# A change to a kernel

A Trainium2 kernel in raw Bass. Each change is traced through the code before it is run; then its result is given, and at the end why.

## The inputs

From the reference program:

~~~python
D_MODEL = 1024
BATCH = 1
SEQ = 512
DEPTH = 1
DEC_BATCH = 8
DEC_SEQ = 1
PAST_LEN = 4096
PAGE_SIZE = 128
D_RNN = D_MODEL
RG_BLOCKS = 16
RG_BW = D_RNN // RG_BLOCKS
CONV_W = 4
RG_C = 8.0
GLA_HEADS = 4
GLA_DK = D_MODEL // 2
GLA_DV = D_MODEL
GLA_DKH = GLA_DK // GLA_HEADS
GLA_DVH = GLA_DV // GLA_HEADS
GLA_RANK = 16
GLA_TAU = 16.0
GLA_CHUNK = 64
N_GROUPS = 4
EXP_PER_GROUP = 8
N_EXPERTS = N_GROUPS * EXP_PER_GROUP
D_EXPERT = 512
TOP_K = 2
MOE_BLOCK = 128
ALPHA = (2.0 * DEPTH) ** 0.25
BETA = (8.0 * DEPTH) ** -0.25
LN_EPS = 1e-5
RMS_EPS = 1e-6
N_IN = 2 * D_RNN + 2 * GLA_DK + 2 * GLA_DV + GLA_RANK + 2 * D_MODEL
kernel_name = 'hawk_gla_hiermoe_deepnorm_adaln_step'
F32 = jnp.float32
~~~

The reference program's inputs, by name, type and shape:

~~~text
x_prompt: float32 [1, 512, 1024]
x_sample: float32 [8, 1, 1024]
state_conv: float32 [1, 8, 3, 1024]
state_rglru: float32 [1, 8, 1024]
state_gla: float32 [1, 8, 4, 128, 256]
c_prompt: float32 [1, 1024]
c_sample: float32 [8, 1024]
w_mod: float32 [1, 1024, 6144]
b_mod: float32 [1, 6144]
w_in: float32 [1, 1024, 7184]
b_in: float32 [1, 7184]
conv_w: float32 [1, 4, 1024]
conv_b: float32 [1, 1024]
rg_wa: float32 [1, 16, 64, 64]
rg_ba: float32 [1, 1024]
rg_wx: float32 [1, 16, 64, 64]
rg_bx: float32 [1, 1024]
rg_lambda: float32 [1, 1024]
gla_wa2: float32 [1, 16, 512]
gla_ba: float32 [1, 512]
gla_norm_g: float32 [1, 256]
p_a: float32 [1, 1024, 1024]
p_b: float32 [1, 1024, 1024]
w_o: float32 [1, 1024, 1024]
ln1_g: float32 [1, 1024]
ln1_b: float32 [1, 1024]
w_grp: float32 [1, 1024, 4]
b_grp: float32 [1, 4]
w_exp: float32 [1, 1024, 32]
b_exp: float32 [1, 32]
we_gate: float32 [1, 32, 1024, 512]
we_up: float32 [1, 32, 1024, 512]
we_down: float32 [1, 32, 512, 1024]
ln2_g: float32 [1, 1024]
ln2_b: float32 [1, 1024]
~~~

## The kernel

This version passes the check below. Parts that the changes do not touch are left out, as marked.

~~~python
from contextlib import ExitStack
import concourse.bass as bass
from concourse import mybir
F32 = mybir.dt.float32
I32 = mybir.dt.int32
ACT = mybir.ActivationFunctionType
ALU = mybir.AluOpType
AX = mybir.AxisListType.X
P = 128
D = 1024
KD = D // P
T = 512
NS = 8
NT = T + NS
HALF = NT // 2
TILES = 5
ORDER = (4, 0, 1, 2, 3)
CONV = 4
HEADS = 4
DKH = 128
DVH = 256
CH = 64
NCH = T // CH
RANK = 16
TAU = 16.0
NG = 4
EPG = 8
NE = NG * EPG
DE = 512
CAP = 64
PAIRS = 2 * NT
NBLK = 48
TW = NBLK + 2
SPLITS = 9
OOB = 1 << 20
ALPHA = 2.0 ** 0.25
LN_EPS = 1e-5
RMS_EPS = 1e-6
BIG = 1e30
WT = KD * 512
R_C = 0
R_CONVST = 9
R_H0 = 33
R_CONVW = 41
R_CONVB = 45
R_BA = 46
R_BX = 47
R_LAM = 48
R_BIN = 49
R_MISC = 56
ROWS = 57
EARLY_MOD = 4
LATE_MOD = {("rx", 1): 4, ("rx", 3): 5, ("ry", 1): 6, ("ry", 3): 7, ("rx", 5): 8, ("rx", 7): 9, ("ry", 5): 10, ("ry", 7): 11}
def plan_jobs():
    jobs = [("pack", 0), ("xt", 0), ("xt", 1)]
    for m in range(3):
        jobs += [("mod", m), ("xt", m + 2)]
    jobs += [("mod", 3), ("modT", 0)]
    for g in range(2):
        for c in range(4 * g, 4 * g + 4):
            jobs.append(("rx", c))
            if c % 2:
                jobs.append(("mod", LATE_MOD[("rx", c)]))
        for c in range(4 * g, 4 * g + 4):
            jobs += [("ry", c), ("ra", c), ("ri", c)]
            if c % 2:
                jobs.append(("mod", LATE_MOD[("ry", c)]))
    jobs += [("qk", c) for c in range(8)] + [("al", 0)] + [("la", c) for c in range(HEADS)]
    for c in range(8):
        jobs.append(("v", c))
        if c:
            jobs.append(("vt", c - 1))
    jobs.append(("vt", 7))
    jobs += [("kt", i) for i in range(4)]
    for n in range(NCH):
        jobs += [("ds", n), ("gg", n), ("os", n)]
    for c in range(4):
        jobs += [("ga", c), ("ss", c)]
    jobs += [("pa", c) for c in range(4)]
    for a, b, g in (("ga", "pa", 1), ("gb", "pb", 0), ("gb", "pb", 1)):
        jobs += [(a, c) for c in range(4 * g, 4 * g + 4)] + [(b, c) for c in range(4 * g, 4 * g + 4)]
    jobs += [("rlT", 0), ("hlT", 0)]
    for p in range(TILES):
        jobs.append(("wo", ORDER[p]))
        if p >= 1:
            jobs += [("ht", ORDER[p - 1]), ("lg", ORDER[p - 1])]
    jobs += [("ht", ORDER[4]), ("lg", ORDER[4]), ("rk", 0), ("plan", 0), ("table", 0)]
    return jobs
JOBS = plan_jobs()
INDEX = {job: n for n, job in enumerate(JOBS)}
WTILES = ([("w_mod", m * 512) for m in range(EARLY_MOD)]
          + [("w_in", c) for c in (0, 1024, 512, 1536, 2048, 2560, 3072, 3584, 4096, 4608)]
          + [("w_in", 5136), ("p_a", 0), ("w_in", 5136 + 512), ("p_a", 512)]
          + [("w_in", 6160), ("p_b", 0), ("w_in", 6160 + 512), ("p_b", 512)]
          + [("w_o", 0), ("w_o", 512)])
MOD_TILES = EARLY_MOD
def ring_slot(t):
    if t == len(WTILES) - 1:
        return 2
    return t % 3 if t < MOD_TILES else (t + 1) % 2
def ring_plan():
    last, turns, plan = {}, {}, []
    for t in range(len(WTILES)):
        s = ring_slot(t)
        turns[s] = turns.get(s, 0) + 1
        plan.append((s, last.get(s), turns[s]))
        last[s] = t
    return plan
RING = ring_plan()
def build(nc, t, outs):
    (y_prompt, y_sample, new_conv_p, new_rg_p, new_gla_p, new_conv_s, new_rg_s, new_gla_s) = outs
    hf_dram = nc.dram_tensor("hf_scratch", (NT, D), F32, kind="Internal").ap()
    mod_dram = nc.dram_tensor("mod_scratch", (9, 6 * D), F32, kind="Internal").ap()
    vs_dram = nc.dram_tensor("v_scratch", (NS, D), F32, kind="Internal").ap()
    pair_dram = nc.dram_tensor("pair_scratch", (PAIRS, D), F32, kind="Internal").ap()
    with ExitStack() as ctx:
        def sem(name):
            return ctx.enter_context(nc.semaphore(name))
        MEM = 53100
        mem = ctx.enter_context(nc.sbuf_tensor("mem", [P, MEM], F32))
        ps = ctx.enter_context(nc.psum_tensor("ps", [P, 8, 512], F32))
        def area(at, *shape):
            n = 1
            for s in shape:
                n *= s
            v = mem[:, at:at + n]
            if len(shape) == 2:
                v = v.rearrange("p (a b) -> p a b", b=shape[1])
            if len(shape) == 3:
                v = v.rearrange("p (a b c) -> p a b c", b=shape[1], c=shape[2])
            return v
        ring = [area(s * WT, KD, 512) for s in range(6)]
        B = 3 * WT
        hT = area(B, KD, NT)
        O = area(B + 4160, KD, NT)
        TB = B + 8320
        xn = [area(TB + 1024 * j, D) for j in range(2)]
        packrows = area(TB + 2048, D)
        v_tok = area(2 * WT, 4, D)
        bd = [area(2 * WT + 1024 * j, KD, P) for j in range(2)]
        x_tok = area(6 * WT, TILES, D)
        mod_sb = area(6 * WT + 5120, 6 * D)
        G = area(6 * WT + 5120, KD, NT)
        A0 = 6 * WT + 5120 + 6144
        A = area(A0, KD, NT)
        Q = area(A0 + 4160, KD, NT)
        mod_w = area(A0 + 4160, KD, 512)
        Z0 = A0 + 8320
        Z = area(Z0, KD, NT)
        L = area(Z0, HEADS, NT)
        K2 = area(Z0 + 2080, HEADS, NT)
        EX = area(TB, HEADS, NT)
# ... lines 153 to 157 left out
        S = [area(Z0, HEADS, DVH), area(Z0 + 1040, HEADS, DVH)]
# ... lines 159 to 179 left out
        def keep(*shape):
            n = 1
            for s in shape:
                n *= s
            v = area(small[0], *shape)
            small[0] += n
            assert small[0] <= MEM, small[0]
            return v
        ident = keep(P)
        ones = keep(P)
# ... lines 190 to 216 left out
        def rtmp(*shape):
            n = 1
            for s in shape:
                n *= s
            v = area(rt[0], *shape)
            rt[0] += n
            assert rt[0] <= TB + 3968
            return v
        LG = rtmp(TILES, NG + NE)
# ... lines 226 to 233 left out
        OH = rtmp(TILES, 2, NE)
        M = rtmp(TILES, NE)
        rank = rtmp(TILES, NE)
        before = rtmp(TILES + 1, NE)
        cnt = rtmp(5, NE)
        hits = rtmp(NE)
        plan_f = rtmp(5)
        plan_i = rtmp(6).bitcast(I32)
        row = rtmp(2)
# ... lines 243 to 252 left out
        blk_f = rtmp(NBLK)
        iota_i = rtmp(64)
        plan = area(Z0 + 3720, 5 * NBLK + 4).bitcast(I32)
        BLK_SLOT, BLK_IN0, BLK_IN1, LD_EXPERT, LD_AFTER = (k * NBLK for k in range(5))
        N_BLK, N_LD, N_EVEN, N_ODD = (5 * NBLK + k for k in range(4))
# ... lines 258 to 260 left out
        idx = area(Z0 + 3584, TW, 2).bitcast(I32)
# ... lines 262 to 337 left out
        plan_ready = sem("plan_ready")
        named_ready = sem("named_ready")
        idx_ready = sem("idx_ready")
        blocks_ready = sem("blocks_ready")
# ... lines 342 to 367 left out
        STARTS_AT_ONE = [s for l in (xt_done, xT_ready, act_ready, tr_done, acT_ready, y_ready)
                         for s in l]
        def rows(i):
            return P if i < 4 else NS
        def slot_banks(job):
            s = 2 * (INDEX[job] % 3)
            return ps[:, s:s + 2, :]
        def two_halves(job):
            return slot_banks(job)[:, :, 0:HALF]
        def halves(v):
            return v.rearrange("p (h n) -> p h n", h=2)
        def await_job(eng, job):
            eng.wait_ge(job_done, INDEX[job] + 1)
        def freed(job):
            return slot_free[INDEX[job] % 3]
        block = ctx.enter_context(nc.Block())
        @block.sync
        def _(sp):
            sp.dma_start(x_tok[0:NS, 4, :], t["x_sample"].rearrange("b o d -> (b o) d")).then_inc(x_in, 16)
            sp.dma_start(x_tok[:, 0:4, :], t["x_prompt"][0].rearrange("(i p) d -> p i d", p=P)).then_inc(x_in, 16)
            def load_tile(n):
                name, col = WTILES[n]
                s, before, _ = RING[n]
                if before is not None:
                    sp.wait_ge(w_used, before + 1)
                sp.dma_start(ring[s], t[name][0][:, col:col + 512].rearrange("(k p) n -> p k n", p=P))\
                  .then_inc(w_in_slot[s], 16)
            def load_late_mod(m):
                if m > EARLY_MOD:
                    sp.wait_ge(job_done, INDEX[("mod", m - 1)] + 1)
                sp.dma_start(mod_w[:], t["w_mod"][0][:, m * 512:(m + 1) * 512].rearrange("(k p) n -> p k n", p=P))\
                  .then_inc(mod_w_in, 16)
# ... lines 400 to 410 left out
            def load_state(b):
                if b >= 2:
                    sp.wait_ge(st_out[b % 2], 16 * (b // 2))
                    sp.wait_ge(job_done, INDEX[("os", b - 2)] + 1)
                else:
                    sp.wait_ge(job_done, INDEX[("kt", 3)] + 1)
                    sp.wait_ge(kt_ready, 1)
                sp.dma_start(st[b % 2], t["state_gla"][0, b].rearrange("h k v -> k h v")).then_inc(st_in[b % 2], 16)
# ... lines 419 to 427 left out
            def load_v(b):
                sp.dma_start(vb.rearrange("p h w -> p (h w)"), vs_dram[b:b + 1, :].to_broadcast([P, D])).then_inc(vb_in, 16)
# ... lines 430 to 463 left out
            def load_expert(slot, m, e):
                w = t[("we_gate", "we_up", "we_down")[m]][0, bass.ds(e, 1) if not isinstance(e, int) else slice(e, e + 1)]
                to = ring[3 * slot + m]
                if m < 2:
                    sp.dma_start(to, w.rearrange("o (p k) n -> p (o k) n", p=P)).then_inc(we_in[3 * slot + m], 16)
                else:
                    sp.dma_start(to.rearrange("p k n -> p (k n)"), w.rearrange("o (p k) n -> p (o k n)", p=P))\
                      .then_inc(we_in[3 * slot + m], 16)
            def store_hf(p):
                i = ORDER[p]
                sp.wait_ge(hf_ready, p + 1)
                sp.dma_start(hf_dram[i * P:i * P + rows(i), :], hf[p % 2][0:rows(i), :]).then_inc(hf_out[p % 2], 16)
            for p in range(4):
                store_hf(p)
            sp.wait_ge(job_done, INDEX[("wo", ORDER[4])] + 1)
            load_expert(0, 0, 0)
            load_expert(0, 1, 0)
            load_expert(0, 2, 0)
            load_expert(1, 0, 1)
            store_hf(4)
            sp.wait_ge(job_done, INDEX[("lg", ORDER[4])] + 1)
            load_expert(1, 1, 1)
            sp.wait_ge(idx_ready, 1)
            for j in range(2):
                sp.wait_ge(xg_in[j], 16)
            load_expert(1, 2, 1)
            sp.wait_ge(blocks_ready, 1)
            sp.wait_ge(started, 1)
            n = sp.value_load(plan[0:1, N_LD:N_LD + 1], min_val=0, max_val=NE)
            with sp.Fori(1, NE // 2) as i:
                for j in range(2):
                    with sp.If(n > i * 2 + j):
                        e = sp.value_load(plan[0:1, bass.ds(i * 2 + (j + LD_EXPERT), 1)], min_val=0, max_val=NE - 1)
                        after = sp.value_load(plan[0:1, bass.ds(i * 2 + (j + LD_AFTER), 1)], min_val=0, max_val=NBLK)
                        for m in range(3):
                            if m != 1:
                                sp.wait_ge(gu_done if m == 0 else dn_done, after + 2)
                                sp.sem_inc(sp_turns, 1)
                            sp.wait_ge(we_in[3 * j + m], i * 16 + 16 * j)
                            load_expert(j, m, e)
            for j, at in ((0, N_EVEN), (1, N_ODD)):
                m = sp.value_load(plan[0:1, at:at + 1], min_val=0, max_val=NBLK // 2)
                sp.wait_ge(moved[j], m * 16 + 16)
                sp.sem_inc(sp_turns, 1)
            for i in ORDER:
                r = rows(i)
                sp.dma_start(yp[i][0:r], pair_dram[2 * P * i:2 * P * i + 2 * r, :].rearrange("(p k) d -> p k d", k=2))\
                  .then_inc(yp_in[i], 16)
            for p, i in enumerate(ORDER):
                sp.wait_ge(y_out_ready, p + 1)
                r = rows(i)
# ... lines 515 to 521 left out
        def _(pool):
            steps = [0]
            def link(ins):
                steps[0] += 1
                ins.then_inc(pool_step, 1)
                pool.wait_ge(pool_step, steps[0])
            link(pool.memset(packrows[0:ROWS, :], 0.0))
            pool.sem_inc(rows_clear, 1)
            link(pool.memset(ident[:], 0.0))
            link(pool.memset(ones[:], 1.0))
            link(pool.memset(maskT[:], 1.0))
            link(pool.affine_select(out=ident[:], in_=ident[:], compare_op=ALU.not_equal, fill=1.0, base=0,
                               pattern=[[-1, P]], channel_multiplier=1))
            link(pool.affine_select(out=upper[:], in_=ones[:], compare_op=ALU.is_ge, fill=0.0, base=-1,
                               pattern=[[1, P]], channel_multiplier=-1))
            link(pool.affine_select(out=sel8[0:9, :], in_=ones[0:9, :], compare_op=ALU.is_ge, fill=0.0, base=-8,
                               pattern=[[0, P]], channel_multiplier=1))
            for q in range(2):
# ... lines 540 to 585 left out
            for j in range(2):
                link(pool.memset(xg[j][0:CAP, :], 0.0))
            pool.wait_ge(idx_ready, 1)
            for j in range(2):
                pool.wait_ge(hf_out[j], 16 * (3 - j))
            def gather(j):
                pool.sem_inc(pool_turns, 1)
                pool.indirect_dma_start(xg[j][0:CAP, :], None, hf_dram,
                                        bass.IndirectOffsetOnAxis(ap=gidx[j][0:CAP, 0:1], axis=0),
                                        bounds_check=NT - 1, oob_is_err=False).then_inc(xg_in[j], 16)
            for j in range(2):
                pool.tensor_copy(gidx[j][0:CAP, :], idx[0:CAP, j, 0:1]).then_inc(gidx_copied, 1)
                pool.wait_ge(gidx_copied, j + 1)
                gather(j)
            pool.wait_ge(blocks_ready, 1)
            n = pool.value_load(plan[0:1, N_BLK:N_BLK + 1], min_val=0, max_val=NBLK)
            def column(b, c):
                return idx[0:CAP, bass.ds(b, 1), c:c + 1].rearrange("p o c -> p (o c)")
            def scatter(i, j):
                pool.wait_ge(moved[j], i * 16 + 16)
                pool.tensor_copy(sidx[j][0:CAP, :], column(i * 2 + j, 1)).then_inc(sidx_copied, 1)
                pool.wait_ge(sidx_copied, i * 2 + (j + 1))
                pool.wait_ge(y_ready[j], i * 2 + 3)
                pool.sem_inc(pool_turns, 1)
                pool.indirect_dma_start(
                    pair_dram, bass.IndirectOffsetOnAxis(ap=sidx[j][0:CAP, 0:1], axis=0),
                    yb[j][0:CAP, :], None, bounds_check=PAIRS - 1, oob_is_err=False).then_inc(moved[j], 16)
# ... lines 613 to 636 left out
        def _(sc):
            steps = [0]
            def link(ins):
                steps[0] += 1
                ins.then_inc(act_step, 1)
                sc.wait_ge(act_step, steps[0])
# ... lines 643 to 661 left out
            def root_x(i):
                sc.wait_ge(rstd_q, i + 1)
                sc.activation(mv[0:rows(i), 2:3], mv[0:rows(i), 1:2], ACT.Sqrt).then_inc(rstd_a, 1)
# ... lines 665 to 670 left out
            def copy_mod(m):
                await_job(sc, ("mod", m))
                for g in range(4):
                    ins = sc.activation(mod_sb[0:9, m * 512 + g * P:m * 512 + (g + 1) * P],
                                        slot_banks(("mod", m))[32 * g:32 * g + 9, 0, 0:P], ACT.Copy)
                    if g < 3:
                        ins.then_inc(mod_ready, 1)
                    else:
                        link(ins)
                sc.sem_inc(mod_ready, 1)
                sc.sem_inc(freed(("mod", m)), 1)
# ... lines 682 to 699 left out
            sc.activation(lam[:, 3, :], lam[:, 2, :], ACT.Ln, bias=1.0).then_inc(lam_a, 1)
            def evacuate(job, out, func, bias, ready, half_view=True):
                await_job(sc, job)
                src = two_halves(job)
                sc.activation(halves(out), src, func, bias=bias).then_inc(freed(job), 1)
                return ready
            def sqrt_step(c):
                sc.wait_ge(th_ready, c + 1)
                sc.activation(rg["sq"][c % 2], rg["th"][c % 2], ACT.Sqrt).then_inc(sqrt_ready, 1)
# ... lines 709 to 758 left out
            def copy_v(c):
                await_job(sc, ("v", c))
                if c >= 2:
                    await_job(sc, ("vt", c - 2))
                link(sc.activation(halves(vf[c % 2]), two_halves(("v", c)), ACT.Identity,
                                   bias=fp[:, c, R_BIN + 3:R_BIN + 4]))
                sc.sem_inc(freed(("v", c)), 1)
                sc.sem_inc(vf_ready, 1)
# ... lines 767 to 780 left out
            def gate(c):
                await_job(sc, ("gg", c))
                sc.activation(halves(G[:, c, :]), two_halves(("gg", c)), ACT.Silu, bias=fp[:, c, R_BIN + 4:R_BIN + 5])\
                  .then_inc(freed(("gg", c)), 1)
# ... lines 785 to 793 left out
            def square(h):
                if h >= 2:
                    await_job(sc, ("ss", h - 2))
                sc.activation(sq[h % 2], O[:, 2 * h:2 * h + 2, :], ACT.Square).then_inc(sq_ready, 1)
            def root(h):
                sc.wait_ge(var_ready, h + 1)
                sc.activation(rms[h % 2], rms[h % 2], ACT.Sqrt).then_inc(rms_ready, 1)
            def merge_gate(job, c):
                dst, row = (Z, 5) if job == "ga" else (Q, 6)
                await_job(sc, (job, c))
                link(sc.activation(halves(dst[:, c, :]), two_halves((job, c)), ACT.Sigmoid,
                                   bias=fp[:, c, R_BIN + row:R_BIN + row + 1]))
                sc.sem_inc(freed((job, c)), 1)
                sc.sem_inc(sig_ready, 1)
# ... lines 808 to 842 left out
            for p, i in enumerate(ORDER):
                for k in range(2):
                    sc.wait_ge(rstd_q, TILES + 2 * p + k + 1)
                    sc.activation(mv[0:rows(i), 2:3], mv[0:rows(i), 1:2], ACT.Sqrt).then_inc(rstd_a, 1)
                await_job(sc, ("ht", i))
                if p >= 2:
                    await_job(sc, ("lg", ORDER[p - 2]))
                v = slot_banks(("ht", i)).rearrange("p h (k n) -> p (h k) n", k=4)[:, :, 0:rows(i)]
                link(sc.activation(hfT[p % 2][:, :, 0:rows(i)], v, ACT.Copy))
                sc.sem_inc(freed(("ht", i)), 1)
# ... lines 853 to 856 left out
            sc.activation(g_m[:, 6, :], g_m[:, 5, :], ACT.Exp).then_inc(ge_a, 1)
            sc.wait_ge(blocks_ready, 1)
            sc.wait_ge(started, 1)
            sc.wait_ge(xt_done[0], 2)
# ... lines 861 to 876 left out
            def weigh(i):
                r = rows(i)
                sc.wait_ge(yp_in[i], 16)
                sc.activation(yp[i][0:r, 0, :], yp[i][0:r, 0, :], ACT.Copy, scale=wpair[0:r, i, 0:1]).then_inc(yw_ready, 1)
# ... lines 881 to 891 left out
        def _(v):
            steps = [0]
            def link(ins):
                steps[0] += 1
                ins.then_inc(dve_step, 1)
                v.wait_ge(dve_step, steps[0])
            roots = [0]
            def layer_stats(x, r, ask, answer):
                link(v.bn_stats(stats[0:r, 0, :], x[:, 0:512]))
                link(v.bn_stats(stats[0:r, 1, :], x[:, 512:1024]))
                link(v.bn_aggr(mv[0:r, 0:2], stats[0:r].rearrange("p a b -> p (a b)")))
                v.tensor_scalar_add(mv[0:r, 1:2], mv[0:r, 1:2], LN_EPS).then_inc(ask, 1)
                roots[0] += 1
                v.wait_ge(answer, roots[0])
                link(v.reciprocal(mv[0:r, 3:4], mv[0:r, 2:3]))
            def normalise(out, x, r):
                return v.tensor_scalar(out, x, mv[0:r, 0:1], mv[0:r, 3:4], ALU.subtract, ALU.mult)
# ... lines 909 to 991 left out
            def copy_vt(c):
                await_job(v, ("vt", c))
                b = slot_banks(("vt", c))
                link(v.tensor_copy(v_tok[:, :, c * P:(c + 1) * P], b[:, 0, :].rearrange("p (i n) -> p i n", i=4)))
                link(v.tensor_copy(v_samp[0:NS, c * P:(c + 1) * P], b[0:NS, 1, 0:P]))
                v.sem_inc(freed(("vt", c)), 1)
                v.sem_inc(vt_ready, 1)
# ... lines 999 to 1040 left out
            def variance(h):
                await_job(v, ("ss", h))
                link(v.tensor_scalar(halves(rms[h % 2]), two_halves(("ss", h)), 1.0 / DVH, RMS_EPS, ALU.mult, ALU.add))
                v.sem_inc(freed(("ss", h)), 1)
                v.sem_inc(var_ready, 1)
            def rescale(h):
                v.wait_ge(rms_ready, h + 1)
                link(v.reciprocal(rms[h % 2][:], rms[h % 2][:]))
                for d in range(2):
                    link(v.scalar_tensor_tensor(O[:, 2 * h + d, :], O[:, 2 * h + d, :], fp[:, 4 + d, R_MISC:R_MISC + 1],
                                                rms[h % 2][:], ALU.mult, ALU.mult))
            def gate(c):
                link(v.tensor_tensor(O[:, c, :], O[:, c, :], G[:, c, :], ALU.mult))
                v.sem_inc(yb_ready, 1)
# ... lines 1055 to 1078 left out
            def modvec(k, i):
                return bc[:, k, :] if i < 4 else mod_sb[0:NS, (2 + k) * D:(3 + k) * D]
            def add_route_bias(i):
                r = rows(i)
                await_job(v, ("lg", i))
                if i == 4:
                    v.wait_ge(iotas, 1)
                link(v.tensor_tensor(LG[0:r, i, :], slot_banks(("lg", i))[0:r, 0, 0:NG + NE], route_b[0:r, :], ALU.add))
                v.sem_inc(freed(("lg", i)), 1)
            v.wait_ge(lnp_in, 32)
            for p, i in enumerate(ORDER):
# ... lines 1090 to 1096 left out
                else:
                    await_job(v, ("wo", i))
                    link(v.tensor_tensor(uh, slot_banks(("wo", i))[0:r], modvec(0, i).rearrange("p (h n) -> p h n", h=2),
                                         ALU.mult))
                    v.sem_inc(freed(("wo", i)), 1)
# ... lines 1102 to 1107 left out
                if p >= 2:
                    v.wait_ge(hf_out[p % 2], 16 * (p // 2))
                    await_job(v, ("ht", ORDER[p - 2]))
                h = hf[p % 2][0:r, :]
                link(normalise(h, x, r))
# ... lines 1113 to 1115 left out
                if p >= 1:
                    add_route_bias(ORDER[p - 1])
            add_route_bias(ORDER[4])
            v.wait_ge(iotas, 1)
            GL = LG[:, :, 0:NG]
            EL = LG[:, :, NG:NG + NE].rearrange("p t (g e) -> p t g e", g=NG)
# ... lines 1122 to 1124 left out
            def first_of(eq, jb, low, oh, n):
                link(v.tensor_tensor(eq, eq, jb, ALU.mult))
                link(v.tensor_reduce(low, eq, AX, ALU.min))
                link(v.tensor_tensor(oh, jb, bro(low, n), ALU.is_equal))
            link(v.tensor_reduce(g_m[:, 0, :], GL, AX, ALU.max))
            link(v.tensor_tensor(g_e[:], GL, bro(g_m[:, 0, :], NG), ALU.subtract))
            v.sem_inc(ge_q, 1)
            link(v.tensor_tensor(g_eq[:], GL, bro(g_m[:, 0, :], NG), ALU.is_equal))
            link(v.tensor_tensor(g_eq[:], g_eq[:], j4b, ALU.mult))
            link(v.tensor_reduce(g_m[:, 1, :], g_eq[:], AX, ALU.min))
            link(v.tensor_tensor(g_eq[:], j4b, bro(g_m[:, 1, :], NG), ALU.is_equal))
            v.wait_ge(ge_a, 1)
            link(v.tensor_reduce(g_m[:, 2, :], g_e[:], AX, ALU.add))
            link(v.reciprocal(g_m[:, 2, :], g_m[:, 2, :]))
            mlg = ml.rearrange("p t (g e) -> p t g e", g=NG)
# ... lines 1140 to 1144 left out
            for k in range(2):
                link(v.tensor_reduce(g_m[:, 3 + k, :], ml[:], AX, ALU.max))
                link(v.tensor_tensor(e_eq[:], ml[:], bro(g_m[:, 3 + k, :], NE), ALU.is_equal))
                first_of(e_eq[:], j32b, g_m[:, 7, :], OH[:, :, k, :], NE)
# ... lines 1149 to 1154 left out
            v.wait_ge(ge_a, 2)
            link(v.tensor_scalar_add(g_m[:, 8, :], g_m[:, 6, :], 1.0))
            link(v.reciprocal(g_m[:, 8, :], g_m[:, 8, :]))
            link(v.tensor_tensor(wpair[:, :, 0], g_m[:, 8, :], g_m[:, 2, :], ALU.mult))
            link(v.tensor_tensor(wpair[:, :, 1], wpair[:, :, 0], g_m[:, 6, :], ALU.mult))
            await_job(v, ("rk", 0))
            rk = slot_banks(("rk", 0))[:, :, 0:TILES * NE].rearrange("p h (t e) -> p h t e", e=NE)
            for i in range(TILES):
                link(v.tensor_tensor(before[:, i + 1, :], before[:, i, :], rk[:, 1, i, :], ALU.add))
            link(v.tensor_tensor(rank[:], rk[:, 0], before[:, 0:TILES, :], ALU.add))
            cb = before[:, TILES, :].unsqueeze(2).to_broadcast([P, NE, SPLITS])
            link(v.tensor_tensor(many[:], cb, m64.unsqueeze(1).to_broadcast([P, NE, SPLITS]), ALU.is_gt))
            link(v.tensor_reduce(cnt[:, 0, :], many[:], AX, ALU.add))
            link(v.tensor_tensor_scan(cnt[:, 1, :], ones[:, 0:NE], cnt[:, 0, :], 0.0, ALU.mult, ALU.add))
            link(v.tensor_tensor(cnt[:, 2, :], cnt[:, 1, :], cnt[:, 0, :], ALU.subtract))
            link(v.tensor_scalar_min(cnt[:, 3, :], cnt[:, 0, :], 1.0))
            link(v.tensor_scalar(cnt[:, 3, 0:2], cnt[:, 0, 0:2], 0.0, 1.0, ALU.mult, ALU.add))
            link(v.tensor_tensor_scan(cnt[:, 4, :], ones[:, 0:NE], cnt[:, 3, :], 0.0, ALU.mult, ALU.add))
            for k, value, limit, weight in (
                    (0, cnt[:, 1, :], row[:, 0:1], cnt[:, 3, :]),
                    (3, cnt[:, 4, :], row[:, 0:1], ones[:, 0:NE]),
                    (4, cnt[:, 4, :], row[:, 1:2], cnt[:, 0, :])):
                link(v.scalar_tensor_tensor(hits[:], value, limit, weight, ALU.is_le, ALU.mult))
                link(v.tensor_reduce(plan_f[:, k:k + 1], hits[:], AX, ALU.add))
            link(v.tensor_scalar_min(plan_f[:, 3:4], plan_f[:, 3:4], float(NE - 1)))
            link(v.tensor_copy(plan_i[:, 0:1], plan_f[:, 0:1]))
            link(v.tensor_single_scalar(plan_i[:, 1:2], plan_i[:, 0:1], 1, ALU.bitwise_and))
            link(v.tensor_scalar_mul(plan_f[:, 0:1], plan_i[:, 1:2], float(3 * WT)))
            for k in range(2):
                link(v.tensor_scalar_add(plan_i[:, 2 + k:3 + k], plan_i[:, 0:1], 2 + k))
            link(v.tensor_single_scalar(plan_i[:, 4:6], plan_i[:, 2:4], 1, ALU.logical_shift_right))
            link(v.tensor_copy(plan_f[:, 1:3], plan_i[:, 4:6]))
            v.sem_inc(plan_ready, 1)
            for k in range(2):
                link(v.tensor_tensor(prod[:, :, k, :], OH[:, :, k, :], rank[:], ALU.mult))
            link(v.tensor_reduce(r1[:], prod[:], AX, ALU.add))
            for k in range(2):
                link(v.tensor_tensor(prod[:, :, k, :], OH[:, :, k, :],
                                     cnt[:, 2, :].unsqueeze(1).to_broadcast([P, TILES, NE]), ALU.mult))
            link(v.tensor_reduce(b1[:], prod[:], AX, ALU.add))
            flat = lambda a: a.rearrange("p t k -> p (t k)")
            wide = lambda a, m: flat(a).unsqueeze(2).to_broadcast([P, 2 * TILES, m])
            link(v.tensor_tensor(ge[:], wide(r1, SPLITS - 1),
                                 m64[:, 1:SPLITS].unsqueeze(1).to_broadcast([P, 2 * TILES, SPLITS - 1]), ALU.is_ge))
            link(v.tensor_reduce(flat(q1), ge[:], AX, ALU.add))
            link(v.scalar_tensor_tensor(place[:], q1[:], -float(CAP), r1[:], ALU.mult, ALU.add))
            link(v.tensor_tensor(block_no[:], b1[:], q1[:], ALU.add))
            link(v.tensor_tensor(place_oh[:], wide(place, CAP), place_no.unsqueeze(1).to_broadcast([P, 2 * TILES, CAP]),
                                 ALU.is_equal))
            link(v.tensor_tensor(block_oh[:], wide(block_no, NBLK), blk_f.unsqueeze(1).to_broadcast([P, 2 * TILES, NBLK]),
                                 ALU.is_equal))
            for m in range(2):
                link(v.tensor_tensor(named[:, :, :, m], block_oh[:], wide(names[:, m], NBLK), ALU.mult))
            v.sem_inc(named_ready, 1)
            await_job(v, ("plan", 0))
            link(v.tensor_copy(plan[0:1, 0:5 * NBLK], slot_banks(("plan", 0))[0:1, 0, 0:5 * NBLK]))
            link(v.tensor_copy(plan[0:1, N_BLK:N_BLK + 1], cnt[0:1, 1, NE - 1:NE]))
            link(v.tensor_copy(plan[0:1, N_LD:N_LD + 1], cnt[0:1, 4, NE - 1:NE]))
            for k in range(2):
                link(v.tensor_scalar_add(plan_i[0:1, k:k + 1], plan[0:1, N_BLK:N_BLK + 1], 1 - k))
            link(v.tensor_single_scalar(plan[0:1, N_EVEN:N_EVEN + 2], plan_i[0:1, 0:2], 1, ALU.logical_shift_right))
            v.sem_inc(blocks_ready, 1)
            await_job(v, ("table", 0))
            link(v.tensor_scalar_add(idx[0:CAP, 0:NBLK, :],
                                     slot_banks(("table", 0))[0:CAP, 0, 0:2 * NBLK].rearrange("p (b c) -> p b c", c=2), float(OOB)))
            link(v.tensor_scalar(idx[0:CAP, NBLK:TW, :], blk_f[0:CAP, 0:2 * (TW - NBLK)].rearrange("p (b c) -> p b c", c=2),
                                 0.0, float(OOB), ALU.mult, ALU.add))
            v.sem_inc(idx_ready, 1)
            n = v.value_load(plan[0:1, N_BLK:N_BLK + 1], min_val=0, max_val=NBLK)
            def take_result(i, j):
                v.wait_ge(dn_done, i * 2 + (j + 3))
                v.wait_ge(moved[j], i * 16 + 16)
                for q in range(2):
                    v.tensor_copy(yb[j][0:CAP, q * 512:(q + 1) * 512], ps[CAP * q:CAP * q + CAP, 4 + j, :])\
                     .then_inc(y_ready[j], 1)
            def two_blocks(i):
                for j in range(2):
                    with v.If(n > i * 2 + j):
                        v.wait_ge(sg_ready[j], i + 1)
                        v.wait_ge(tr_done[j], i + 1)
                        v.tensor_tensor(act[j][0:CAP, :], sg[j][CAP:2 * CAP, :], ps[CAP:2 * CAP, 2 + j, :], ALU.mult)\
                         .then_inc(act_ready[j], 1)
                    if j == 1:
# ... lines 1238 to 1242 left out
            two_blocks(0)
            with v.Fori(1, NBLK // 2) as i:
                two_blocks(i)
            for p, i in enumerate(ORDER):
                r = rows(i)
                x = x_tok[0:r, i, :]
# ... lines 1249 to 1263 left out
        def _(pe):
            def start(job):
                n = INDEX[job]
                if n >= 3:
                    pe.wait_ge(slot_free[n % 3], n // 3)
                return slot_banks(job)
            def done(ins):
                ins.then_inc(job_done, 1)
            tiles = [0]
            def weight_tile():
                s, _, turn = RING[tiles[0]]
                tiles[0] += 1
                pe.wait_ge(w_in_slot[s], 16 * turn)
                return ring[s]
            def tile_used():
                pe.sem_inc(w_used, 1)
            def project_half(out, h, w, col, m, src):
                for k in range(KD):
                    ins = pe.matmul(out[0:m, h, 0:HALF], w[:, k, col:col + m], src[:, k, h * HALF:(h + 1) * HALF],
                                    start=(k == 0), stop=(k == KD - 1))
                return ins
            def project(job, w, col, m, src):
                out = start(job)
                for h in range(2):
                    ins = project_half(out, h, w, col, m, src)
                done(ins)
            pe.wait_ge(pack_in, 16 * 14)
            pe.wait_ge(consts, 1)
# ... lines 1292 to 1295 left out
            def transpose_x(i):
                out = start(("xt", i))
                pe.wait_ge(xn_ready, i + 1)
                r = rows(i)
                for k in range(KD):
                    ins = pe.transpose(out[:, k // 4, (k % 4) * P:(k % 4) * P + r], xn[i % 2][0:r, k * P:(k + 1) * P],
                                       ident[0:r, 0:r])
                done(ins)
            def modulation(m, w):
                out = start(("mod", m))
                for k in range(KD + 1):
                    for g in range(4):
                        o = out[32 * g:32 * g + 9, 0, 0:P]
                        if k < KD:
                            pe.matmul(o, cs[:, k, :], w[:, k, g * P:(g + 1) * P], start=(k == 0), stop=False)
                        else:
                            ins = pe.matmul(o, ones[0:1, 0:9], mod_sb[0:1, m * 512 + g * P:m * 512 + (g + 1) * P],
                                            start=False, stop=True)
                done(ins)
            def late_modulation(job):
                if job in LATE_MOD:
                    m = LATE_MOD[job]
                    pe.wait_ge(mod_w_in, 16 * (m - EARLY_MOD + 1))
                    modulation(m, mod_w)
# ... lines 1320 to 1336 left out
            def last_of_tile(job):
                pe.wait_ge(job_done, INDEX[job] + 1)
                tile_used()
# ... lines 1340 to 1374 left out
            def v_transpose(c):
                pe.wait_ge(vf_ready, c + 1)
                out = start(("vt", c))
                for i in range(4):
                    pe.transpose(out[:, 0, i * P:(i + 1) * P], vf[c % 2][:, i * P:(i + 1) * P], ident[:])
                done(pe.transpose(out[0:NS, 1, 0:P], vf[c % 2][:, T:NT], ident[:]))
# ... lines 1381 to 1397 left out
            for n in range(NCH):
# ... lines 1399 to 1433 left out
                for hd in range(8):
                    ins = pe.matmul(out[:, 0, hd:hd + 1], st[n % 2][:, hd // 2, (hd % 2) * P:(hd % 2 + 1) * P],
                                    qs[:, hd // 2, n:n + 1], start=True, stop=True)
                done(ins)
            def squares(h):
                pe.wait_ge(sq_ready, h + 1)
                out = start(("ss", h))
                for half in range(2):
                    for d in range(2):
                        ins = pe.matmul(out[:, half, 0:HALF], ones[:], sq[h % 2][:, d, half * HALF:(half + 1) * HALF],
                                        start=(d == 0), stop=(d == 1))
                done(ins)
            for a, b, src, ready in (("ga", "pa", A, ya_ready), ("gb", "pb", O, yb_ready)):
                for g in range(2):
# ... lines 1448 to 1458 left out
            for job, src, m in (("rlT", rl, 11), ("hlT", hl, 9)):
                out = start((job, 0))
                for k in range(KD):
                    ins = pe.transpose(out[0:m, k // 4, (k % 4) * P:(k % 4 + 1) * P], src[:, k, :], ident[:])
                done(ins)
            def route(p):
                i = ORDER[p]
                r = rows(i)
                pe.wait_ge(hf_ready, p + 1)
                out = start(("ht", i))
                for k in range(KD):
                    ins = pe.transpose(out[:, k // 4, (k % 4) * P:(k % 4) * P + r], hf[p % 2][0:r, k * P:(k + 1) * P],
                                       ident[0:r, 0:r])
                done(ins)
                pe.wait_ge(hfT_ready, p + 1)
                out = start(("lg", i))
                for k in range(KD):
                    ins = pe.matmul(out[0:r, 0, 0:NG + NE], hfT[p % 2][:, k, 0:r], route_w[:, k, :],
                                    start=(k == 0), stop=(k == KD - 1))
                done(ins)
            pe.wait_ge(z_ready, KD)
            wo = [weight_tile(), weight_tile()]
            for p, i in enumerate(ORDER):
                r = rows(i)
                out = start(("wo", i))
# ... lines 1484 to 1488 left out
                                            start=(k == 0), stop=(k == KD - 1))
                for h in range(2 if i < 4 else 0):
                    for k in range(KD):
                        ins = pe.matmul(out[0:r, h, :], Z[:, k, i * P:i * P + r], wo[h][:, k, :],
                                        start=(k == 0), stop=(k == KD - 1))
                done(ins)
                if p >= 1:
                    route(p - 1)
            route(4)
            pe.wait_ge(m_ready, 1)
            out = start(("rk", 0))
            for h, w in enumerate((upper, ones)):
                pe.matmul(out[:, h, 0:4 * NE], w[:], M[:, 0:4, :].rearrange("p t e -> p (t e)"), start=True, stop=True)
                ins = pe.matmul(out[:, h, 4 * NE:5 * NE], w[0:NS, :], M[0:NS, 4, :], start=True, stop=True)
            done(ins)
            pe.wait_ge(plan_ready, 1)
            out = start(("plan", 0))
            for k in range(5):
                ins = pe.matmul(out[0:1, 0, k * NBLK:(k + 1) * NBLK], plan_f[:, k:k + 1], ident[:, 0:NBLK],
                                start=True, stop=True)
            done(ins)
            pe.wait_ge(named_ready, 1)
            out = start(("table", 0))
            for n in range(2 * TILES):
                r = rows(n // 2)
                ins = pe.matmul(out[0:CAP, 0, 0:2 * NBLK], place_oh[0:r, n, :], named[0:r, n].rearrange("p b c -> p (b c)"),
                                start=(n == 0), stop=(n == 2 * TILES - 1))
            done(ins)
            def transpose_rows(j):
                pe.sem_inc(pe_turns, 1)
                for k in range(KD):
                    ins = pe.transpose(ps[:, j, k * CAP:(k + 1) * CAP],
                                       xg[j][0:CAP, :].rearrange("s (p k) -> s k p", k=KD)[:, k, :], ident[0:CAP, 0:CAP])
                ins.then_inc(xt_done[j], 1)
            def gate_up(j, slot):
                for k in range(KD):
                    for q in range(2):
                        ins = pe.matmul(ps[CAP * q:CAP * q + CAP, 2 + j, :], xT[j][:, k, :], ring[3 * slot + q][:, k, :],
                                        start=(k == 0), stop=(k == KD - 1))
                ins.then_inc(gu_done, 1)
            def down(j, slot):
                wd = ring[3 * slot + 2].rearrange("p k n -> p (k n)").rearrange("p (k n) -> p k n", k=4)
                for k in range(4):
                    for q in range(2):
                        ins = pe.matmul(ps[CAP * q:CAP * q + CAP, 4 + j, :], acT[j][:, k, :],
                                        wd[:, k, q * 512:(q + 1) * 512], start=(k == 0), stop=(k == 3))
                ins.then_inc(dn_done, 1)
            pe.wait_ge(started, 1)
            pe.wait_ge(blocks_ready, 1)
            pe.wait_ge(xg_in[0], 16)
            transpose_rows(0)
            n = pe.value_load(plan[0:1, N_BLK:N_BLK + 1], min_val=0, max_val=NBLK)
            def weights_of(b):
                return (pe.value_load(plan[0:1, bass.ds(b + BLK_SLOT, 1)], min_val=0, max_val=3 * WT),
                        pe.value_load(plan[0:1, bass.ds(b + BLK_IN0, 1)], min_val=1, max_val=NE),
                        pe.value_load(plan[0:1, bass.ds(b + BLK_IN1, 1)], min_val=1, max_val=NE))
            def finish(i, j):
                pe.wait_ge(acT_ready[j], i + 2)
                pe.wait_ge(y_ready[j], i * 2 + 1)
                lies, in0, in1 = weights_of(i * 2 + j)
                pe.wait_ge(we_in[2], in0 * 16)
                pe.wait_ge(we_in[5], in1 * 16)
                for slot in range(2):
                    with pe.If(lies < 1 if slot == 0 else lies > 0):
                        down(j, slot)
            def two_blocks(i):
                for j in range(2):
# ... lines 1556 to 1574 left out
                    with pe.If(n > i * 2 + j):
# ... lines 1576 to 1578 left out
                        for k in range(4):
                            ins = pe.transpose(ps[:, 6 + j, k * CAP:(k + 1) * CAP],
                                               act[j][0:CAP, :].rearrange("s (p k) -> s k p", k=4)[:, k, :],
                                               ident[0:CAP, 0:CAP])
                        ins.then_inc(tr_done[j], 1)
            two_blocks(0)
            with pe.Fori(1, NBLK // 2) as i:
                two_blocks(i)
_INS = ["x_prompt", "x_sample", "state_conv", "state_rglru", "state_gla", "c_prompt", "c_sample", "w_mod", "b_mod",
# ... lines 1588 to 1590 left out
_OUTS = [(1, T, D), (NS, 1, D), (1, 1, CONV - 1, D), (1, 1, D), (1, 1, HEADS, DKH, DVH), (1, NS, CONV - 1, D),
         (1, NS, D), (1, NS, HEADS, DKH, DVH)]
def kernel(**inputs):
# ... lines 1594 to 1598 left out
    for name in _INS:
        a = np.ascontiguousarray(inputs[name])
        arrays[f"in_{name}"] = a
        t[name] = nc.dram_tensor(f"in_{name}", a.shape, mybir.dt.from_np(a.dtype), kind="ExternalInput").ap()
    outs = [nc.dram_tensor(f"out_{i}", s, F32, kind="ExternalOutput").ap() for i, s in enumerate(_OUTS)]
# ... lines 1604 to 1607 left out
~~~

## The check

Each version is built for the chip and then run in the instruction-level simulator with its race detector on. The run must end, and the outputs must be finite and agree with the reference within bounds. A version can fail by a data race, a semaphore race, a deadlock, NaN or inf, wrong values, a read of memory that it has not written, or a refusal by the build. The simulator fills memory that was never written with NaN and refuses most reads of bytes that still belong to an earlier tile.

## Change 1, to the kernel above

~~~diff
--- before.py
+++ after.py
@@ -84,7 +84,7 @@
         jobs.append(("wo", ORDER[p]))
         if p >= 1:
             jobs += [("ht", ORDER[p - 1]), ("lg", ORDER[p - 1])]
-    jobs += [("ht", ORDER[4]), ("lg", ORDER[4]), ("rk", 0), ("plan", 0), ("table", 0)]
+    jobs += [("ht", ORDER[4]), ("lg", ORDER[4]), ("rk", 0), ("table", 0), ("plan", 0)]
     return jobs
 JOBS = plan_jobs()
 INDEX = {job: n for n, job in enumerate(JOBS)}
@@ -1167,24 +1167,6 @@
             link(v.tensor_reduce(cnt[:, 0, :], many[:], AX, ALU.add))
             link(v.tensor_tensor_scan(cnt[:, 1, :], ones[:, 0:NE], cnt[:, 0, :], 0.0, ALU.mult, ALU.add))
             link(v.tensor_tensor(cnt[:, 2, :], cnt[:, 1, :], cnt[:, 0, :], ALU.subtract))
-            link(v.tensor_scalar_min(cnt[:, 3, :], cnt[:, 0, :], 1.0))
-            link(v.tensor_scalar(cnt[:, 3, 0:2], cnt[:, 0, 0:2], 0.0, 1.0, ALU.mult, ALU.add))
-            link(v.tensor_tensor_scan(cnt[:, 4, :], ones[:, 0:NE], cnt[:, 3, :], 0.0, ALU.mult, ALU.add))
-            for k, value, limit, weight in (
-                    (0, cnt[:, 1, :], row[:, 0:1], cnt[:, 3, :]),
-                    (3, cnt[:, 4, :], row[:, 0:1], ones[:, 0:NE]),
-                    (4, cnt[:, 4, :], row[:, 1:2], cnt[:, 0, :])):
-                link(v.scalar_tensor_tensor(hits[:], value, limit, weight, ALU.is_le, ALU.mult))
-                link(v.tensor_reduce(plan_f[:, k:k + 1], hits[:], AX, ALU.add))
-            link(v.tensor_scalar_min(plan_f[:, 3:4], plan_f[:, 3:4], float(NE - 1)))
-            link(v.tensor_copy(plan_i[:, 0:1], plan_f[:, 0:1]))
-            link(v.tensor_single_scalar(plan_i[:, 1:2], plan_i[:, 0:1], 1, ALU.bitwise_and))
-            link(v.tensor_scalar_mul(plan_f[:, 0:1], plan_i[:, 1:2], float(3 * WT)))
-            for k in range(2):
-                link(v.tensor_scalar_add(plan_i[:, 2 + k:3 + k], plan_i[:, 0:1], 2 + k))
-            link(v.tensor_single_scalar(plan_i[:, 4:6], plan_i[:, 2:4], 1, ALU.logical_shift_right))
-            link(v.tensor_copy(plan_f[:, 1:3], plan_i[:, 4:6]))
-            v.sem_inc(plan_ready, 1)
             for k in range(2):
                 link(v.tensor_tensor(prod[:, :, k, :], OH[:, :, k, :], rank[:], ALU.mult))
             link(v.tensor_reduce(r1[:], prod[:], AX, ALU.add))
@@ -1206,6 +1188,30 @@
             for m in range(2):
                 link(v.tensor_tensor(named[:, :, :, m], block_oh[:], wide(names[:, m], NBLK), ALU.mult))
             v.sem_inc(named_ready, 1)
+            link(v.tensor_scalar_min(cnt[:, 3, :], cnt[:, 0, :], 1.0))
+            link(v.tensor_scalar(cnt[:, 3, 0:2], cnt[:, 0, 0:2], 0.0, 1.0, ALU.mult, ALU.add))
+            link(v.tensor_tensor_scan(cnt[:, 4, :], ones[:, 0:NE], cnt[:, 3, :], 0.0, ALU.mult, ALU.add))
+            for k, value, limit, weight in (
+                    (0, cnt[:, 1, :], row[:, 0:1], cnt[:, 3, :]),
+                    (3, cnt[:, 4, :], row[:, 0:1], ones[:, 0:NE]),
+                    (4, cnt[:, 4, :], row[:, 1:2], cnt[:, 0, :])):
+                link(v.scalar_tensor_tensor(hits[:], value, limit, weight, ALU.is_le, ALU.mult))
+                link(v.tensor_reduce(plan_f[:, k:k + 1], hits[:], AX, ALU.add))
+            link(v.tensor_scalar_min(plan_f[:, 3:4], plan_f[:, 3:4], float(NE - 1)))
+            link(v.tensor_copy(plan_i[:, 0:1], plan_f[:, 0:1]))
+            link(v.tensor_single_scalar(plan_i[:, 1:2], plan_i[:, 0:1], 1, ALU.bitwise_and))
+            link(v.tensor_scalar_mul(plan_f[:, 0:1], plan_i[:, 1:2], float(3 * WT)))
+            for k in range(2):
+                link(v.tensor_scalar_add(plan_i[:, 2 + k:3 + k], plan_i[:, 0:1], 2 + k))
+            link(v.tensor_single_scalar(plan_i[:, 4:6], plan_i[:, 2:4], 1, ALU.logical_shift_right))
+            link(v.tensor_copy(plan_f[:, 1:3], plan_i[:, 4:6]))
+            v.sem_inc(plan_ready, 1)
+            await_job(v, ("table", 0))
+            link(v.tensor_scalar_add(idx[0:CAP, 0:NBLK, :],
+                                     slot_banks(("table", 0))[0:CAP, 0, 0:2 * NBLK].rearrange("p (b c) -> p b c", c=2), float(OOB)))
+            link(v.tensor_scalar(idx[0:CAP, NBLK:TW, :], blk_f[0:CAP, 0:2 * (TW - NBLK)].rearrange("p (b c) -> p b c", c=2),
+                                 0.0, float(OOB), ALU.mult, ALU.add))
+            v.sem_inc(idx_ready, 1)
             await_job(v, ("plan", 0))
             link(v.tensor_copy(plan[0:1, 0:5 * NBLK], slot_banks(("plan", 0))[0:1, 0, 0:5 * NBLK]))
             link(v.tensor_copy(plan[0:1, N_BLK:N_BLK + 1], cnt[0:1, 1, NE - 1:NE]))
@@ -1214,12 +1220,6 @@
                 link(v.tensor_scalar_add(plan_i[0:1, k:k + 1], plan[0:1, N_BLK:N_BLK + 1], 1 - k))
             link(v.tensor_single_scalar(plan[0:1, N_EVEN:N_EVEN + 2], plan_i[0:1, 0:2], 1, ALU.logical_shift_right))
             v.sem_inc(blocks_ready, 1)
-            await_job(v, ("table", 0))
-            link(v.tensor_scalar_add(idx[0:CAP, 0:NBLK, :],
-                                     slot_banks(("table", 0))[0:CAP, 0, 0:2 * NBLK].rearrange("p (b c) -> p b c", c=2), float(OOB)))
-            link(v.tensor_scalar(idx[0:CAP, NBLK:TW, :], blk_f[0:CAP, 0:2 * (TW - NBLK)].rearrange("p (b c) -> p b c", c=2),
-                                 0.0, float(OOB), ALU.mult, ALU.add))
-            v.sem_inc(idx_ready, 1)
             n = v.value_load(plan[0:1, N_BLK:N_BLK + 1], min_val=0, max_val=NBLK)
             def take_result(i, j):
                 v.wait_ge(dn_done, i * 2 + (j + 3))
@@ -1501,18 +1501,18 @@
                 pe.matmul(out[:, h, 0:4 * NE], w[:], M[:, 0:4, :].rearrange("p t e -> p (t e)"), start=True, stop=True)
                 ins = pe.matmul(out[:, h, 4 * NE:5 * NE], w[0:NS, :], M[0:NS, 4, :], start=True, stop=True)
             done(ins)
-            pe.wait_ge(plan_ready, 1)
-            out = start(("plan", 0))
-            for k in range(5):
-                ins = pe.matmul(out[0:1, 0, k * NBLK:(k + 1) * NBLK], plan_f[:, k:k + 1], ident[:, 0:NBLK],
-                                start=True, stop=True)
-            done(ins)
             pe.wait_ge(named_ready, 1)
             out = start(("table", 0))
             for n in range(2 * TILES):
                 r = rows(n // 2)
                 ins = pe.matmul(out[0:CAP, 0, 0:2 * NBLK], place_oh[0:r, n, :], named[0:r, n].rearrange("p b c -> p (b c)"),
                                 start=(n == 0), stop=(n == 2 * TILES - 1))
+            done(ins)
+            pe.wait_ge(plan_ready, 1)
+            out = start(("plan", 0))
+            for k in range(5):
+                ins = pe.matmul(out[0:1, 0, k * NBLK:(k + 1) * NBLK], plan_f[:, k:k + 1], ident[:, 0:NBLK],
+                                start=True, stop=True)
             done(ins)
             def transpose_rows(j):
                 pe.sem_inc(pe_turns, 1)
~~~

### Trace

1. Hunks in order.
 - `plan_jobs`: the tail becomes `("rk", 0), ("table", 0), ("plan", 0)`, so `INDEX`, slots and banks of the last two jobs swap.
 - DVE, removal: the `cnt[:, 3]`, `cnt[:, 4]`, `plan_f`, `plan_i` work and `sem_inc(plan_ready)` leave their old place.
 - DVE, insertion: that work now follows `named_ready`; then come the `table` wait, the `idx` writes and `idx_ready`, ahead of the `plan` wait.
 - DVE, second removal: the `idx` writes no longer follow `blocks_ready`.
 - PE: the `table` matmuls move ahead of the `plan_ready` wait and the `plan` matmuls.

2. Does the job order stay consistent? With rk at index n, table is n+1 and plan n+2. PE issues rk, table, plan, each ending in one `done(ins)`, so `job_done` counts match the new `INDEX`. The swapped slots were last used by `("ht", ORDER[4])` at n-2 and `("lg", ORDER[4])` at n-1. Scalar frees the first by `sc.sem_inc(freed(("ht", i)), 1)`, DVE the second in `add_route_bias(ORDER[4])`, which runs before routing. Both slots open without either new job.

3. Is there a cycle? PE waits `named_ready`, runs table, waits `plan_ready`, runs plan. DVE raises `named_ready`, then `plan_ready`, and only then waits for table and plan. Each increment precedes the wait that needs it. No deadlock.

4. Do moved values still have their inputs? The `named` path reads `cnt[:, 2, :]`, `rank`, `OH` and `blk_f`; none comes from the moved block. The moved block reads `cnt[:, 0]` and `cnt[:, 1]`, written earlier and not rewritten on DVE in between. `place_oh` and `named` are complete at `named_ready`, and `plan_f` at `plan_ready`. Values are right as far as DVE and PE alone go.

5. Who uses `idx_ready`, and what did it imply? Formerly it came after `blocks_ready`, so it meant that all routing work was over. Now, after it, PE may still read `plan_f` for the plan matmuls, and DVE still has:
 `plan[0:1, N_BLK...]` from `cnt[0:1, 1, NE - 1:NE]`, `N_LD` from `cnt[0:1, 4, NE - 1:NE]`, two writes to `plan_i[0:1, k:k + 1]`, and a read of `plan_i[0:1, 0:2]`.

6. Which SP work passes on `idx_ready` alone? SP runs `sp.wait_ge(idx_ready, 1)`, then `xg_in[0]` and `xg_in[1]` to 16, then `load_expert(1, 2, 1)`; only afterwards `sp.wait_ge(blocks_ready, 1)`. The load writes `ring[3 * 1 + 2]`, i.e. `ring[5]`.

7. Where is `ring[5]`? `WT` is 8*512 = 4096 words, so it covers words 20480 to 24576. `B` is 12288 and `TB` is 12288 + 8320 = 20608. `rtmp` asserts `rt[0] <= TB + 3968`, which is 24576, exactly the end of `ring[5]`. The start value of `rt[0]` is left out. Could `cnt`, `plan_f` and `plan_i` sit below 20480? `ring[4]` (16384 to 20480) is loaded after `("lg", ORDER[4])` by `load_expert(1, 1, 1)`, and `ring[0]` to `ring[3]` after the last `wo`. Both come without a wait on the routing arithmetic, so a passing kernel cannot keep live routing scratch there. The scratch lies inside `ring[5]`.

8. Do the `xg_in` waits order the load behind the plan tail? Pool waits `idx_ready`, then `hf_out[j]`, copies `gidx`, and gathers; its `blocks_ready` wait comes after both gathers. The `hf_out` increments come from the `hf` stores. Nothing in that chain depends on job plan, `plan_ready` consumption by PE, or `blocks_ready`. Concretely, `idx_ready` = 1, both gathers land, SP issues the write of `ring[5]`, while DVE may stand at `await_job(v, ("plan", 0))` or at the `cnt` copies. The load's write and the `cnt`/`plan_i` accesses are unordered. The same holds for PE's reading of `plan_f`. This is a real fault.

9. Remaining consumers. PE and scalar wait `blocks_ready`, which now follows `idx_ready`; PE's bank use after it also follows both DVE evacuations. `pool.value_load` of `plan` still waits `blocks_ready`. Pool's `xg` clears precede its `idx_ready` wait, so the gathers overwrite space already claimed. These close.

10. Weighing. Timing could let the two gathers hide the plan tail, since the Trainium skill puts about 2 µs of fixed cost on a DMA, so values may well come out right. But no semaphore makes that order, and the race detector judges the missing edge. If the load did win, the block counts would be corrupted, which is the same race seen later. Forecast: an unordered write of `ring[5]` by the expert load against DVE's and PE's use of `cnt`, `plan_i` and `plan_f`.

Verdict before the run: it fails with a data race (chance of passing: 6 in 100).

### Result

The version failed with a data race.

~~~text
RaceCondition: Single-core race (core 0)
WRITE(mem) without proper synchronization with prior op READ(mem) which is PE instruction #2231, but this WRITE is only synchronized with PE instructions through #2230. The current op is SDMA packets on HWDGE queue of SP (qSPDynamicHW) engines 0,1,2,3,4,5,6,7,8,9,10,11,12,13,14,15 (#77 on engine 0).
Prior Instruction I-5619 :  PE Matmult wait:S[slot_free1]>=54 out=[dt.float32@ps_set+1024:[[4096, 1], [1, 48]]] in=[dt.float32@mem_set+48320:[[53100, 128], [1, 48]], dt.float32@mem_set+22277:[[53100, 128], [1, 1]]] start_tensor_calc=True stop_tensor_calc=True tile_size=(128, 32) tile_position=(0, 0) 
Current Instruction I-205 :  SP DMACopy wait:S[xg_in1]>=16 out=[dt.float32@mem_set+20480:[[53100, 128], [1, 4096]]] in=[dt.float32@in_we_down_set+524288:[[4096, 128], [1, 4096]]] queue=qSPDynamicHW mode=Copy oob_is_err=True cce_op=AluOpType.bypass single_packet=False ant_dge_precooked=True  update:S[we_in5]+=16
~~~

## Trying a fix

Step 8 found it: DMACopy I-205 writes `ring[5]`, words 20480 to 24576, unordered after PE #2231's read of `plan_f` at 22277; its PE ordering ends at #2230. `load_expert(1, 2, 1)` needs `blocks_ready`, which follows PE's plan job and DVE's tail; SP's wait keeps the gathers early.

~~~diff
--- before.py
+++ after.py
@@ -487,6 +487,6 @@
             for j in range(2):
                 sp.wait_ge(xg_in[j], 16)
+            sp.wait_ge(blocks_ready, 1)
             load_expert(1, 2, 1)
-            sp.wait_ge(blocks_ready, 1)
             sp.wait_ge(started, 1)
             n = sp.value_load(plan[0:1, N_LD:N_LD + 1], min_val=0, max_val=NE)
~~~

DVE raises `blocks_ready` after `job_done` for the plan and after its linked uses of `cnt` and `plan_i`, so the load follows every printed scratch access. No count changes. No cycle appears: DVE's path to `blocks_ready` does not need this load, and SP already waits for that semaphore. The remaining risk is an alias in the left-out lines, such as the place of `gidx`, now written during the plan tail; that looks small. Chance of passing: 90 in 100.

The patched version passed the check.

The pass confirms that the missing order was the load's: with the moved wait, PE's plan job and DVE's tail precede the write of `ring[5]`. The patch cures the fault and adds no order that those readers do not need. The earlier `idx_ready` and gathers stay; only the load's overlap with the plan tail is given up. The message named PE's read, not DVE's uses, and the patched version was not run on a chip.

## Why change 1 failed

The rule is that a write must be ordered after every earlier use of its bytes; between a PE read and a DMA's write, as here, a semaphore path has to give that order. It comes from the message; the Trainium skill's architecture overview also calls unsynchronised concurrent access a real hazard. Before the change DVE raised `idx_ready` after `blocks_ready`, so SP's wait covered the plan job too. A chip lacks the order as well; whether bytes would be lost there is not run.

The trace in hindsight. The forecast before the change was right. Steps 5 to 8 decided it: the new meaning of `idx_ready`, the SP load that passes on it, the overlap with the scratch, and the gathers that add no edge to the plan job. Recounted, rk, table and plan are jobs 161, 162 and 163, so step 2's slot reasoning holds. Step 7 inferred the scratch's place because the start of `rt[0]` is left out; the message settles it for `plan_f`, and `rtmp` hands out `cnt` shortly before `plan_f` and `plan_i` right after it, so both lie in `ring[5]` too. Step 10's remark that the gathers might hide the tail is not run.

To carry over. When a change raises a semaphore earlier on its engine, list every waiter on it and what each then overwrites, and check that the work now left after the increment, on any engine, does not still use those bytes, under any name, with no other wait to order it, as the routing scratch used `ring[5]` here.
